# A change to a kernel

A Trainium2 kernel in Tile. Each change is traced through the code before it is run; then its result is given, and at the end why.

## The inputs

From the reference program:

~~~python
D_MODEL = 1024
BATCH = 1
SEQ = 1024
DEPTH = 1
DEC_BATCH = 1
DEC_SEQ = 32
PAST_LEN = 1024
CHUNK = 64
D_ATT = D_MODEL // 2
D_SSM = D_MODEL // 2
D_MIX = D_ATT + D_SSM
N_HEADS = D_ATT // 64
HEAD_DIM = 64
SSM_GROUP = 16
N_SSM_GROUPS = D_SSM // SSM_GROUP
STATE_DIM = 64
Q_BLOCK = 128
EPS = 1e-6
D_IN = 4 * D_ATT + 2 * D_SSM
kernel_name = 'hymba_s5_stickbreaking_stream_step'
~~~

The reference program's inputs, by name, type and shape:

~~~text
x_prompt: float32 [1, 1024, 1024]
x_sample: float32 [1, 32, 1024]
cache_k: float32 [1, 1, 1024, 8, 64]
cache_v: float32 [1, 1, 1024, 8, 64]
state_ssm_re: float32 [1, 1, 32, 64]
state_ssm_im: float32 [1, 1, 32, 64]
ln_g: float32 [1, 1024]
w_in: float32 [1, 1024, 3072]
ssm_a_re: float32 [1, 32, 64]
ssm_a_im: float32 [1, 32, 64]
ssm_log_dt: float32 [1, 32]
ssm_b_re: float32 [1, 32, 64, 16]
ssm_b_im: float32 [1, 32, 64, 16]
ssm_c_re: float32 [1, 32, 16, 64]
ssm_c_im: float32 [1, 32, 16, 64]
ssm_d: float32 [1, 512]
w_glu: float32 [1, 512, 512]
b_glu: float32 [1, 512]
g_att: float32 [1, 512]
g_ssm: float32 [1, 512]
w_out: float32 [1, 1024, 1024]
final_g: float32 [1024]
~~~

## The kernel

This version passes the check below. Parts that the changes do not touch are left out, as marked.

~~~python
import math
from contextlib import ExitStack
import concourse.bass as bass
import concourse.tile as tile
from concourse import mybir
from concourse._compat import with_exitstack
F32 = mybir.dt.float32
F32R = mybir.dt.float32r
BF = mybir.dt.bfloat16
I32 = mybir.dt.int32
AF = mybir.ActivationFunctionType
OP = mybir.AluOpType
D = 1024
TP = 1024
TS = 32
T = TP + TS
H = 8
KT = D // 128
EPS = 1e-6
TC = [(0, 256), (256, 384), (640, 416)]
NM = 416
NCH = 133
NB = 134
NK = 25
RSS = 47
RSW = 60
LEAD = 1
WARM = 9
SQP = ()
SQD = 0
WL = {1: ((1, slice(0, 1)),), 2: ((0, slice(1, 3)), (1, slice(1, 3))), 4: ((0, slice(3, 8)),), 5: ((1, slice(3, 8)),)}
PREP = [("w", 1, slice(0, 1)), ("x", 1), ("w", 0, slice(1, 3)), ("w", 1, slice(1, 3)), ("x", 2), ("p", 3), ("s", 0), ("x", 3), ("w", 0, slice(3, 5)), ("p", 3), ("x", 4), ("w", 1, slice(3, 5)), ("s", 1), ("p", 4), ("x", 5), ("w", 0, slice(5, 8)), ("s", 2), ("p", 5), ("x", 6), ("w", 1, slice(5, 8)), ("x", 7), ("l", 4), ("l", 5), ("p", 60), ("s", 3), ("s", 4), ("s", 5), ("s", 6), ("s", 7)]
PST = 44
TMB = 2
WDVE = 8
OY = 2000.0
OZ = 3000.0
PUT = 1
WAIT = {'md': (0, 0, 4, 2), 'Tm': (10, 14, 7, 8), 'ud': (1, 1, 2, 5), 'ul': (2, 1, 1, 1), 'yd': (1, 2, 2, 2), 'yj': (5, 0, 2, 3), 'W': (5, 2, 1, 1), 'U': (8, 6, 3, 10), 'b': (2, 1, 1, 1), 'S': (1, 1, 1, 1), 'V': (1, 1, 1, 1), 'glu': (11, 11, 10), 'T': (1, 1, 1, 1), 'y': (17, 10, 16, 14), 'gate': (10, 10, 10, 11)}
MAGIC = 12582912.0
TURN = 6.2831845
NEG = -1e30
CW = 1057
RATIO = (2.15, 1.2, 1.35, 1.05, 1.6, 0.7, 1.55, 0.95)
LAG = 2
GPW = (128, 256, 384, 512, 640, 896, 1024)
ST = 2
DY = 1800.0
WY = 500.0
WSTEP = {(1, 1): 0, (2, 1): 256, (2, 5): 512}
DEC = [(2, 1, 3), (3, 0, 1)]
EARLY = (0,)
ORDER = [f"{n}{m}" for n in "us" for m in range(4)] + [f"g{p}" for p in EARLY] + ["q0", "k0", "v0"]
# ... lines 54 to 59 left out
def hymba_step(ctx, tc, xT, xn, w_in, ln_g, kcT, vc, w_glu, b_glu, w_out, g_att, g_ssm, final_g,
# ... lines 61 to 63 left out
    const = ctx.enter_context(tc.tile_pool(name="const", bufs=1))
    big = ctx.enter_context(tc.tile_pool(name="big", bufs=1))
    wst = ctx.enter_context(tc.tile_pool(name="wst", bufs=2))
    dram = ctx.enter_context(tc.tile_pool(name="dram", bufs=1, space=bass.MemoryType.DRAM))
    psum = ctx.enter_context(tc.tile_pool(name="psum", bufs=1, space=bass.MemoryType.PSUM))
    ctx.enter_context(tc.manual_schedule())
    def pt(tag, n):
        return psum.tile([128, 512], F32, name=tag, tag=tag, bufs=n)
    def p_pj():
        return pt("pj", 2)
    def p_z():
        return pt("z", 2)
    def p_tr():
        return pt("tr", 2)
    def p_pv():
        return pt("pv", 2)
    def act(out, in_, f=AF.Copy, **kw):
        nc.scalar.activation(out, in_, f, **kw)
    def tt(out, a, b, op, eng=None):
        (eng or nc.vector).tensor_tensor(out, a, b, op)
    def ts(out, a, s1, s2, o1, o2=None, eng=None):
        if o2 is None:
            (eng or nc.vector).tensor_scalar(out, a, s1, None, o1)
        else:
            (eng or nc.vector).tensor_scalar(out, a, s1, s2, o1, o2)
    lng = const.tile([128, KT], F32, name="lng")
    xh = big.tile([128, KT, T], F32R, name="xh")
    xl = big.tile([128, KT, T], F32R, name="xl")
    raw_t, hi_t, lo_t = {}, {}, {}
    NWC = 24
    def w_load(ci):
        r = wst.tile([128, KT // 2, 128], F32, name="w_raw")
        nc.scalar.dma_start(r, w_in[ci // 2][:, KT // 2 * (ci % 2):KT // 2 * (ci % 2 + 1)])
        raw_t[ci] = r
    def w_split(ci, eng=None):
        if ci % 2 == 0:
            hi_t[ci // 2] = wst.tile([128, KT, 128], F32R, name="w_hi")
            lo_t[ci // 2] = wst.tile([128, KT, 128], F32R, name="w_lo")
        c = slice(KT // 2 * (ci % 2), KT // 2 * (ci % 2 + 1))
        h, l = hi_t[ci // 2][:, c], lo_t[ci // 2][:, c]
        act(h, raw_t[ci])
        tt(l, raw_t.pop(ci), h, OP.subtract, eng or nc.gpsimd)
    U0, GS0 = 0, 4
    V, QK, GA = [[ORDER.index(f"{a}{p}") for p in range(4)] for a in ("v", "q", "g")]
    ident = const.tile([128, 128], F32, name="ident")
    identb = const.tile([128, 128], BF, name="identb")
    maskb = const.tile([128, 160], BF, name="maskb")
    ones = const.tile([128, 1], F32, name="ones")
    nc.vector.memset(ones, 1.0)
    mhalf = const.tile([128, 1], F32, name="mhalf")
    nc.vector.memset(mhalf, -0.5)
    gatt = const.tile([128, 4], F32, name="gatt")
    gssm = const.tile([128, 4], F32, name="gssm")
    bglu = const.tile([128, 4], F32, name="bglu")
    rsA = const.tile([128, 9], F32, name="rsA")
    rsS = const.tile([128, 9], F32, name="rsS")
    Q = {}
    def open_pair0():
        p0 = ctx.enter_context(tc.tile_pool(name="p0", bufs=1))
        Q["A"] = p0.tile([128, TP], F32R, name="qA")
        Q["K"] = p0.tile([128, TP], F32R, name="kA")
        qB[0] = p0.tile([128, TP], F32R, name="qB0")
        kB[0] = p0.tile([128, TP], F32R, name="kB0")
        Q["KL"] = p0.tile([128, TP], F32R, name="kLA")
        kL[0] = p0.tile([128, TP], F32R, name="kL0")
        nc.gpsimd.memset(Q["KL"][64:128].bitcast(F32), 0.0)
        nc.gpsimd.memset(kL[0][0:64].bitcast(F32), 0.0)
        vS[0] = p0.tile([128, 8, 256], F32R, name="vS0")
        for nm in ("BDh", "BDl"):
            Q[nm] = p0.tile([128, 4, 128], F32R, name=nm)
            nc.gpsimd.memset(Q[nm].bitcast(F32), 0.0)
        Q["KSh"] = p0.tile([128, 4, TS], F32R, name="KSh")
        Q["KSl"] = p0.tile([128, 4, TS], F32R, name="KSl")
        Q["p"] = p0
    qB, kB, kL, vS = {}, {}, {}, {}
    kvst = ctx.enter_context(tc.tile_pool(name="kvst", bufs=2))
    ssm_d = dram.tile([128, 4, T], F32, name="ssm_d")
    att_d = dram.tile([128, 4, T], F32, name="att_d")
    gs_d = dram.tile([128, 4, T], F32, name="gs_d")
    tga_d = dram.tile([128, 4, T], F32, name="tga_d")
    yp_d = dram.tile([T, D], F32, name="yp_d")
    vs_d = dram.tile([TS, 4, 128], F32, name="vs_d")
    def rsqrt(out, src, inv_n, t1, t2):
        g = nc.gpsimd
        ts(t1, src, inv_n, EPS, OP.mult, OP.add, g)
        tt(out, t1, mhalf[:t1.shape[0]].to_broadcast(list(t1.shape)), OP.pow, g)
        tt(t2, out, out, OP.mult, g)
        tt(t2, t2, t1, OP.mult, g)
        ts(t2, t2, -0.5, 1.5, OP.mult, OP.add, g)
        tt(out, out, t2, OP.mult, g)
    def sums(rs, sq):
        pp = p_tr()
        s_, a_, b_ = rsc, rst[:, 0], rst[:, 1]
        nc.vector.memset(s_, 1.0)
        for b in range(9):
            n = min(128, T - 128 * b)
            nc.tensor.matmul(pp[:n, b:b + 1], sq[:, 128 * b:128 * b + n], ones,
                             start=True, stop=True)
        nc.vector.tensor_copy(s_[:, 0:8], pp[:, 0:8])
        nc.vector.tensor_copy(s_[0:TS, 8:9], pp[0:TS, 8:9])
        rsqrt(rs, s_, 1.0 / 512, a_, b_)
    s2 = ExitStack()
    ss = s2.enter_context(tc.tile_pool(name="ss", bufs=1))
    pin = ss.tile([128, 3, 16], F32, name="pin")
    mds = [dram.tile([256, 128], F32, name=f"md{i}") for i in range(2)]
    zz = ss.tile([128, 128], F32, name="zz", tag="WT")
    nc.vector.memset(zz, 0.0)
    xTr = xT.rearrange("(k p) t -> p k t", p=128)
    rsx = const.tile([128, T], F32, name="rsx")
    xin = tc.tile_pool(name="xin", bufs=1, side="right")
    xp = xin.__enter__()
    def x_split(k, c=slice(0, T)):
        act(xh[:, k, c], xr[k][:, c], scale=lng[:, k:k + 1])
        nc.vector.scalar_tensor_tensor(xl[:, k, c], xr[k][:, c], lng[:, k:k + 1], xh[:, k, c], OP.mult, OP.subtract)
    def x_sq(k):
        act(xr[k], xr[k], AF.Square)
        if 0 < k < 4:
            tt(xr[0], xr[0], xr[k], OP.add, nc.gpsimd)
        elif k > 4:
            tt(xr[4], xr[4], xr[k], OP.add)
        if k == 7:
            tt(xr[0], xr[0], xr[4], OP.add)
    rsc = const.tile([128, 9], F32, name="rsc")
    rst = const.tile([128, 2, 9], F32, name="rst")
    def x_rs():
# ... lines 189 to 197 left out
        for i, (t0, n) in enumerate(TC):
# ... lines 199 to 203 left out
            act(rsx[:, t0:t0 + n], pb[:, :n])
            done.add(f"rs{i}")
            yield 3 if i == 0 else 1
    def blk(b):
        return min(128, T - 128 * b), slice(128 * b, min(T, 128 * b + 128))
    w01 = [ss.tile([128, KT, 128], F32, name="w01", tag="U", bufs=2) for _ in range(2)]
    def w01_load(c, k, eng=None):
        (eng or nc.sync).dma_start(w01[c][:, k], w_in[c][:, k])
    def w01_split(c, k):
        act(hi_t[c][:, k], w01[c][:, k])
        tt(lo_t[c][:, k], w01[c][:, k], hi_t[c][:, k], OP.subtract)
    P = ss.tile([128, 24, 16], F32, name="P")
    PW = ss.tile([128, 2, 16, 9], F32, name="PW")
    n_p = [0]
    def pv():
        n_p[0] += 1
        return P[:, n_p[0] - 1]
    def stt(out, a, sc, b_, o1, o2):
        nc.vector.scalar_tensor_tensor(out, a, sc, b_, o1, o2)
    def exp_(out, x, t1, t2):
# ... lines 224 to 240 left out
        ki = ss.tile([128, 16], I32, name="ki")
# ... lines 242 to 246 left out
    are, aim, ldt = pin[:, 0], pin[:, 1], pin[:, 2]
    dt, mag, ang, fr, fi, w1, w2, w3, phi, den, x1, x2, sn, cs_, ar1 = [pv() for _ in range(15)]
    def params_a():
        nc.gpsimd.memset(PW[:, 0, :, 0:1], 1.0)
        nc.gpsimd.memset(PW[:, 1, :, 0:1], 0.0)
        yield from exp_(dt, ldt, w1, w2)
        tt(ang, aim, dt, OP.mult)
        yield
# ... lines 255 to 269 left out
        yield
        yield from exp_(mag, w3, w1, w2)
        for src in (mag, m8, m8):
            tt(m8, src, src, OP.mult)
# ... lines 274 to 285 left out
    def some(n):
        for _ in range(n):
            next(pa, None)
    xr = [xp.tile([128, T], F32, name=f"xr{k}") for k in range(KT)]
    for c in range(2):
        hi_t[c] = wst.tile([128, KT, 128], F32R, name="w_hi")
        lo_t[c] = wst.tile([128, KT, 128], F32R, name="w_lo")
# ... lines 293 to 308 left out
    cst = ss.tile([128, 160], F32, name="cst", tag="V", bufs=2)
# ... lines 310 to 321 left out
    for o in PREP:
# ... lines 323 to 330 left out
        else:
            w_load(o[1])
    tasks, done = [], set()
    now = [0]
    def spawn(g):
        tasks.append([0, g])
    def tick():
        now[0] += 1
        for t in list(tasks):
            w = t[0]
            if (w not in done) if isinstance(w, str) else (w > now[0]):
                continue
            try:
                w = next(t[1])
            except StopIteration:
                tasks.remove(t)
                continue
            t[0] = w if isinstance(w, str) else now[0] + w
    def p_c():
        n_b[0] += 1
        return p_pv() if n_b[0] % 3 == 2 else p_pj()
    def after(f, m):
        if m >= 0:
            yield f"{f}{m}"
    n_b = [0]
    later = []
    def run_later():
        for f in list(later):
            f[0] -= 1
            if f[0] <= 0:
                later.remove(f)
                f[1]()
# ... lines 363 to 406 left out
    def put(dst, src):
        later.append([PUT, lambda: nc.sync.dma_start(dst, src)])
    def scaled(i, t0, n, ps, st):
        o = st.tile([128, NM], F32, name="kv_out")
        tt(o[:, :n], ps[:, :n], rsx[:, t0:t0 + n], OP.mult)
        return o
    def flush():
        while later:
            run_later()
# ... lines 416 to 449 left out
    def split_v(p, st):
        def evac(i, t0, n, ps):
            vo = scaled(i, t0, n, ps, st)
            put(vT_out[p * 128:(p + 1) * 128, t0:t0 + n], vo[:, :n])
            def fin():
# ... lines 455 to 463 left out
                if m < n:
                    e = pp[0:TS, nb * 128:(nb + 1) * 128]
                    vn = st.tile([128, NM], F32, name="kv_out")
# ... lines 467 to 470 left out
    def silu(i, t0, n, ps, st, dst):
        zo = scaled(i, t0, n, ps, st)
        sg = st.tile([128, NM], F32, name="kv_out")
        act(sg[:, :n], zo[:, :n], AF.Sigmoid)
        tt(sg[:, :n], sg[:, :n], zo[:, :n], OP.mult)
        put(dst[:, t0:t0 + n], sg[:, :n])
    def ga_evac(p, st):
        def evac(i, t0, n, ps):
            silu(i, t0, n, ps, st, tga_d[:, p])
        return evac
    def stack_v(dst, src):
        for hh in range(2):
            act(dst[:, :, 192 * hh:192 * hh + 64], src[:, :, 64 * hh:64 * hh + 64])
        for hh in range(2):
            tt(dst[:, :, 64 + 64 * hh:128 + 64 * hh], src[:, :, 64 * hh:64 * hh + 64],
               dst[:, :, 192 * hh:192 * hh + 64], OP.subtract)
    def drain(g):
        for _ in g:
            pass
    with ExitStack() as s1:
        Y1 = {}
        def open_y1():
            nc.vector.tensor_copy(identb, ident)
            nc.vector.tensor_copy(maskb, cst)
            xin.__exit__(None, None, None)
            y1 = s1.enter_context(tc.tile_pool(name="y1", bufs=1, side="right"))
            Y1["y"] = y1.tile([128, 4, T], F32, name="y_nat")
            Y1["p"] = y1
            done.add("open")
        h0t = ss.tile([128, 2, 16], F32, name="h0t")
        nc.sync.dma_start(h0t, h0)
        bm = ss.tile([128, 2, 16, 16], F32, name="bm", tag="Y")
        nc.sync.dma_start(bm, bmat)
        dst = ss.tile([128, 32], F32, name="dst")
        nc.sync.dma_start(dst, dsk)
        kidx = ss.tile([128, NK], F32, name="kidx")
        nc.sync.dma_start(kidx, consts_in[:, 288:288 + NK])
        gp = nc.gpsimd
        hpi = ss.tile([128, 1], F32, name="hpi")
        nc.vector.memset(hpi, math.pi / 2)
        def sincos(s_out, c_out, u, t1):
            act(s_out, u, AF.Sin, scale=TURN)
            stt(t1, u, -1.0, u, OP.mult, OP.min)
            act(c_out, t1, AF.Sin, scale=TURN, bias=hpi)
        def cms(ore, oim, ar, ai, br, bi, t, eng=None, conj=False):
            for o, a, b, c, d, f in ((ore, ar, br, ai, bi, conj), (oim, ar, bi, ai, br, not conj)):
                tt(o, a, b, OP.mult, eng)
                yield
                tt(t, c, d, OP.mult, eng)
                yield
                tt(o, o, t, OP.add if f else OP.subtract, eng)
                yield
        def cm(*a):
            for _ in cms(*a):
                pass
        def cmw(out, a, s, b, t):
            n = out.shape[1] // 2
            tt(t, s, b[:, n:3 * n], OP.mult)
            yield
            tt(out, a, b[:, 0:2 * n], OP.mult)
            yield
            tt(out, out, t, OP.add)
            yield
        def cmr(out, a, b, t, conj=False):
            r = [a[:, i:i + 1].to_broadcast(list(b.shape)) for i in range(2)]
            tt(t, r[1], b[:, ::-1], OP.mult)
            yield
            tt(out, r[0], b, OP.mult)
            yield
            for i in range(2):
                tt(out[:, i], out[:, i], t[:, i], OP.add if conj == (i == 0) else OP.subtract)
                yield
        bb = ss.tile([128, 2, 16, 16], F32, name="bb")
        fin = ss.tile([128, 4, 16], F32, name="fin")
        def params_b():
            tt(x1, are, are, OP.mult)
            tt(x2, aim, aim, OP.mult)
            tt(den, x1, x2, OP.add)
            nc.vector.reciprocal(den, den)
            sincos(sn, cs_, phi, x1)
            tt(PW[:, 0, :, 1], mag, cs_, OP.mult)
            tt(PW[:, 1, :, 1], mag, sn, OP.mult)
        def params_c():
            t9 = ss.tile([128, 16, 8], F32, name="t9", tag="Ms")
            for s in (1, 2, 4):
                br = PW[:, 0, :, s:s + 1].to_broadcast([128, 16, s])
                bi = PW[:, 1, :, s:s + 1].to_broadcast([128, 16, s])
                cm(PW[:, 0, :, s + 1:2 * s + 1], PW[:, 1, :, s + 1:2 * s + 1],
                   PW[:, 0, :, 1:s + 1], PW[:, 1, :, 1:s + 1], br, bi, t9[:, :, :s])
        def params_d():
            yield "pb"
            ai1 = PW[:, 1, :, 1]
            ts(ar1, PW[:, 0, :, 1], -1.0, None, OP.add)
            tt(x1, ar1, are, OP.mult)
            tt(x2, ai1, aim, OP.mult)
            tt(sn, ai1, are, OP.mult)
            tt(cs_, ar1, aim, OP.mult)
            tt(x1, x1, x2, OP.add)
            tt(x2, sn, cs_, OP.subtract)
            tt(fr, x1, den, OP.mult)
            tt(fi, x2, den, OP.mult)
            tb = ss.tile([128, 16, 16], F32, name="tb", tag="tW")
            frb = fr[:, :, None].to_broadcast([128, 16, 16])
            fib = fi[:, :, None].to_broadcast([128, 16, 16])
            for _ in cms(bb[:, 0], bb[:, 1], bm[:, 0], bm[:, 1], frb, fib, tb):
                yield 1
            done.add("pd")
        M = {m: {} for m in range(4)}
        RT = ss.tile([128, 2, 16, NK], F32, name="RT")
        def angles():
            u = ss.tile([128, 16, NK], F32, name="ang_u", tag="E")
            v = ss.tile([128, 16, NK], F32, name="ang_v", tag="W")
            sb = [128, 16, NK]
            kb = kidx[:, None, :].to_broadcast(sb)
            yield "pa"
            tt(v, kb, p8[:, :, None].to_broadcast(sb), OP.mult)
            yield 1
            ts(v, v, MAGIC, MAGIC, OP.add, OP.subtract)
            yield 1
            tt(u, kb, ph[:, :, None].to_broadcast(sb), OP.mult)
            yield 1
            tt(u, u, v, OP.subtract)
            yield 1
            tt(v, kb, pl[:, :, None].to_broadcast(sb), OP.mult)
            yield 1
            tt(u, u, v, OP.add)
            yield 1
            ts(u, u, 0.5, -0.5, OP.min, OP.max)
            yield 1
            sincos(RT[:, 1], RT[:, 0], u, v)
            params_b()
            done.add("pb")
            yield 2
            params_c()
            done.add("pc")
        def s_tables(m):
            z = M[m]
            g = slice(4 * m, 4 * m + 4)
            yield from after("V", m - 1)
            yield from after("T", m - 1)
            cb = ss.tile([128, 2, 4, 32], F32, name="cb")
            nc.sync.dma_start(cb, cbd[:, :, g])
            cv = ss.tile([128, 3, 4, 16], F32, name="cv")
            nc.sync.dma_start(cv[:, 0:2], cvec[:, :, g])
            ts(cb[:, 1], cb[:, 1], -1.0, None, OP.mult, None, gp)
            ts(cv[:, 1], cv[:, 1], -1.0, None, OP.mult, None, gp)
            gp.tensor_copy(cv[:, 2], cv[:, 0])
            yield "pc"
            Pm = ss.tile([128, 5, 4, 9], F32, name="Pm")
            act(Pm[:, 0:2], PW[:, 0:1, g].to_broadcast([128, 2, 4, 9]))
            act(Pm[:, 2], PW[:, 1, g], scale=-1.0)
            act(Pm[:, 3], PW[:, 1, g])
            act(Pm[:, 4], PW[:, 1, g], scale=-1.0)
            sh = [128, 8, 8, 16]
            def two(t, i, c=None):
                a = t[:, i:i + 2].rearrange("p r q k -> p (r q) k")
                return (a if c is None else a[:, :, c][:, :, ::-1])[..., None].to_broadcast(sh)
            def three(t):
                return t.rearrange("p r q c -> p (r q) c")[:, :, None, :].to_broadcast([128, 12, 8, 16])
            yield "pd"
            Bm = ss.tile([128, 3, 4, 16], F32, name="Bm")
            act(Bm[:, 0:2], bb[:, :, g])
            act(Bm[:, 2], bb[:, 0, g])
            W = ss.tile([128, 2, 4, 8, 16], F32, name="W")
            t = ss.tile([128, 8, 8, 16], F32, name="tW")
            for _ in cmw(W.rearrange("p r q j c -> p (r q) j c"), two(Pm, 0, slice(0, 8)),
                         two(Pm, 2, slice(0, 8)), three(Bm), t):
                yield 1
            z.update(cb=cb, W=W)
            done.add(f"W{m}")
            FT = ss.tile([128, 3, 4, 8], F32, name="FT")
            act(FT[:, 0:2], RT[:, 0:1, g, 16:24].to_broadcast([128, 2, 4, 8]))
            act(FT[:, 2], RT[:, 1, g, 16:24], scale=-1.0)
            NR = ss.tile([128, 2, 4, 16], F32, name="NR")
            act(NR, RT[:, :, g, 0:16])
            if m == 0:
                yield "rs2"
            yield from after("S", m - 2)
            rot = z["rot"] = ss.tile([128, 2, 4, NB], F32, name="rot", bufs=2)
            ro = rot.rearrange("p r q n -> p (r q) n")[:, :, 0:128].rearrange("p q (a b) -> p q a b", b=16)
            s4 = [128, 4, 8, 16]
            for r, f in ((0, FT[:, 2]), (1, RT[:, 1, g, 16:24])):
                tt(t[:, 4 * r:4 * r + 4], f[..., None].to_broadcast(s4),
                   RT[:, 1 - r, g, None, 0:16].to_broadcast(s4), OP.mult)
                yield 1
            tt(ro, two(FT, 0), NR.rearrange("p r q k -> p (r q) k")[:, :, None, :].to_broadcast(sh), OP.mult)
            yield 1
            tt(ro, ro, t, OP.add)
            yield 1
            act(rot[:, :, :, 128], RT[:, :, g, 24])
            act(rot[:, :, :, 129:NB], RT[:, :, g, 0:5])
            dec = z["dec"] = ss.tile([128, 4, NB], F32, name="dec", bufs=2)
            act(dec, m8[:, g][:, :, None].to_broadcast([128, 4, NB]))
            gp.memset(dec[:, :, 0:1], 0.0)
            gp.memset(dec[:, :, 129:130], 0.0)
            done.add(f"rot{m}")
            yield from after("Y", m - 2)
            V = z["V"] = ss.tile([128, 2, 4, 8, 16], F32, name="V", bufs=2)
            for _ in cmw(V.rearrange("p r q j c -> p (r q) j c"), two(Pm, 0, slice(1, 9)),
                         two(Pm, 3, slice(1, 9)), three(cv), t):
                yield 1
            done.add(f"V{m}")
        def s_mats(m):
            z = M[m]
            yield f"W{m}"
            yield WAIT["W"][m]
            yield from after("B", m - 1)
            W, cb = z["W"], z["cb"]
            WT = ss.tile([128, 2, 4, 128], F32, name="WT")
            for r in range(2):
                pp = p_tr()
                for a in range(4):
                    nc.tensor.transpose(pp[:, a * 128:(a + 1) * 128],
                                        W[:, r, a].rearrange("p j c -> p (j c)"), ident)
                act(WT[:, r], pp.rearrange("p (a b) -> p a b", a=4))
                yield 1
            pm = p_tr()
            for a in range(4):
                o = pm[:, a * 32:(a + 1) * 32]
                nc.tensor.matmul(o, W[:, 0, a].rearrange("p j c -> p (j c)"), cb[:, 0, a],
                                 start=True, stop=False)
                nc.tensor.matmul(o, W[:, 1, a].rearrange("p j c -> p (j c)"), cb[:, 1, a],
                                 start=False, stop=True)
            Ms = ss.tile([128, 16, 8], F32, name="Ms")
            act(Ms, pm[:, :128].rearrange("p (g c) -> p c g", c=16))
            yield 1
            dd = ss.tile([128, 16, 8], F32, name="dd")
            rr = slice(96, 128)
            tt(dd[rr], ident[rr, 112:128][:, :, None].to_broadcast([32, 16, 8]),
               dst[rr, 8 * m:8 * m + 8][:, None, :].to_broadcast([32, 16, 8]), OP.mult)
            tt(Ms[rr], Ms[rr], dd[rr], OP.add)
            md = mds[m % 2]
            if WAIT["md"][m]:
                yield WAIT["md"][m]
            nc.sync.dma_start(md[0:128], Ms.rearrange("p c g -> p (c g)"))
            z["WT"] = WT
            done.add(f"T{m}")
            yield from after("Y", m - TMB)
            yield "open"
            Tm = Y1["p"].tile([128, 8, 128], F32, name="Tm", bufs=TMB)
            if WAIT["Tm"][m]:
                yield WAIT["Tm"][m]
            nc.sync.dma_start(Tm, bass.AP(tensor=md.tensor, offset=md.offset,
                                          ap=[[2048, 8], [128, 16], [2048, 8], [1, 128]]))
            z["Tm"] = Tm
            done.add(f"M{m}")
        def u_store(m, uj):
            if WAIT["ud"][m]:
                yield WAIT["ud"][m]
            UD[m] = dram.tile([8, 128, NCH], F32, name="ud", bufs=4)
            nc.sync.dma_start(UD[m].rearrange("j p n -> p j n"), uj)
            done.add(f"u{m}")
        def u_raw(m):
            uj = ss.tile([128, 8, NCH], F32, name="uj", bufs=2)
            def scale(i, t0, n):
                yield f"rs{i}"
                for o, r, c in parts(t0, n):
                    tt(uj[:, :, o], uj[:, :, o], jn(rsx[:, c]), OP.mult)
                if i == 2:
                    yield from u_store(m, uj)
            def evac(i, t0, n, ps):
                if i == 0:
                    nc.gpsimd.memset(uj[:, :, 128:129], 0.0)
                for o, r, c in parts(t0, n):
                    act(uj[:, :, o], jn(ps[:, r]))
                spawn(scale(i, t0, n))
            return evac
        def parts(t0, n):
            mm = min(n, TP - t0)
            return [(slice(c, c + (e - a) // 8), slice(a, e), slice(t0 + a, t0 + e))
                    for a, e, c in ((0, mm, t0 // 8), (mm, n, 129)) if e > a]
        def jn(a):
            return a.rearrange("p (n j) -> p j n", j=8)
        def u_evac(m):
            uj = None
            def evac(i, t0, n, ps):
                nonlocal uj
                if i == 0:
                    uj = ss.tile([128, 8, NCH], F32, name="uj", bufs=2)
                    nc.gpsimd.memset(uj[:, :, 128:129], 0.0)
                for o, r, c in parts(t0, n):
                    tt(uj[:, :, o], jn(ps[:, r]), jn(rsx[:, c]), OP.mult)
                if i == 2:
                    spawn(u_store(m, uj))
            return evac
        UD = {}
        def u_load(m):
            yield f"u{m}"
            yield from after("Y", m - 2)
            yield WAIT["ul"][m]
            U = ss.tile([128, 8, NCH], F32, name="U", bufs=2)
            nc.sync.dma_start(U, UD[m].rearrange("j (c g) n -> (j c) g n", g=8))
            M[m]["U"] = U
            done.add(f"U{m}")
        def s_states(m):
            z = M[m]
            yield f"U{m}"
            yield WAIT["U"][m]
            yield f"T{m}"
            yield WAIT["T"][m]
            yield from after("Y", m - 2)
            U, WT, rot, dec = z["U"], z["WT"], z["rot"], z["dec"]
            yield "open"
            b = Y1["p"].tile([128, 2, 4, NB], F32, name="bst", bufs=2)
            for a in range(4):
                pb = p_tr()
                for r in range(2):
                    for g2 in range(2):
                        nc.tensor.matmul(pb[g2 * 64:g2 * 64 + 64, r * NCH:(r + 1) * NCH],
                                         WT[:, r, a, g2 * 64:g2 * 64 + 64], U[:, 2 * a + g2],
                                         start=True, stop=True)
                act(b[:, :, a, 1:NB], pb[:, :2 * NCH].rearrange("p (r n) -> p r n", r=2))
                yield 1
            done.add(f"B{m}")
            yield from after("S", m - 1)
            E = ss.tile([128, 2, 4, NB], F32, name="E")
            t = ss.tile([128, 2, 4, NB], F32, name="st_t")
            n1 = slice(1, NB)
            gp.memset(E[:, :, :, 0:1], 0.0)
            yield f"rot{m}"
            yield WAIT["b"][m]
            for _ in cmr(E[..., n1], rot[..., n1], b[..., n1], t[..., n1], True):
                yield 1
            nc.vector.tensor_copy(E[:, :, :, 129], h0t[:, :, 4 * m:4 * m + 4])
            for r in range(2):
                nc.vector.tensor_tensor_scan(E[:, r].rearrange("p a n -> p (a n)"),
                                             dec.rearrange("p a n -> p (a n)"),
                                             E[:, r].rearrange("p a n -> p (a n)"), 0.0,
                                             OP.mult, OP.add)
                yield 1
            for _ in cmr(b, rot, E, t):
                yield 1
            f4 = fin.rearrange("p (s r) g -> p s r g", r=2)
            for i_, n in ((0, 128), (1, 133)):
                act(f4[:, i_, :, 4 * m:4 * m + 4], b[:, :, :, n])
            z["S"] = b
            done.add(f"S{m}")
        def s_out(m):
            z = M[m]
            yield f"S{m}"
            yield f"V{m}"
            yield f"M{m}"
            yield WAIT["S"][m]
            U, Tm, V, S = z["U"], z["Tm"], z["V"], z["S"]
            Tg = Tm.rearrange("p i (c g) -> p (i c) g", g=8)
            Y = ss.tile([128, 8, NCH], F32, name="Y")
            Yv = Y.rearrange("p (a h) n -> p h a n", h=2)
            for a0 in (0, 2):
                py = [p_z(), p_z()]
                for a in (a0, a0 + 1):
                    o = [py[g2][:, (a - a0) * NCH:(a - a0 + 1) * NCH] for g2 in range(2)]
                    for g2 in range(2):
                        nc.tensor.matmul(o[g2], Tg[:, :, 2 * a + g2], U[:, 2 * a + g2], start=True, stop=False)
                    if a == 0:
                        yield WAIT["V"][m]
                    for g2 in range(2):
                        r = slice(64 * g2, 64 * g2 + 64)
                        for ri in range(2):
                            nc.tensor.matmul(o[g2], V[r, ri, a].rearrange("p i c -> p (i c)"),
                                             S[r, ri, a, 0:NCH], start=False, stop=(ri == 1))
                for g2 in range(2):
                    act(Yv[:, g2, a0:a0 + 2], py[g2][:, :2 * NCH].rearrange("p (g n) -> p g n", g=2),
                        AF.Gelu_apprx_tanh)
                yield 1
            yd = dram.tile([128, 8, NCH], F32, name="yd", bufs=2)
            if WAIT["yd"][m]:
                yield WAIT["yd"][m]
            nc.sync.dma_start(yd, Y)
            if WAIT["yj"][m]:
                yield WAIT["yj"][m]
            yj = ss.tile([128, 8, NCH], F32, name="yj", tag="uj", bufs=2)
            nc.sync.dma_start(yj, yd.rearrange("(i c) g n -> (c g) i n", c=16))
            done.add(f"Y{m}")
            yield WAIT["y"][m]
            act(Y1["y"][:, m, 0:TP].rearrange("p (n i) -> p i n", i=8), yj[:, ::-1, 0:128])
            act(Y1["y"][:, m, TP:T].rearrange("p (n i) -> p i n", i=8), yj[:, ::-1, 129:133])
            done.add(f"y{m}")
        def gs_evac(m):
            def evac(i, t0, n, ps):
                put(gs_d[:, m, t0:t0 + n], scaled(i, t0, n, ps, kvst)[:, :n])
            return evac
        ev = {}
        def at_step(slot, k, f, *a):
            ev.setdefault((slot, k), []).append((f, a))
        def slot(i, g):
            for k, _ in enumerate(g):
                tick()
                for f, a in ev.pop((i + k // 24, k % 24), []):
                    f(*a)
            assert not [e for e in ev if e[0] == i], ev
        at_step(RSS // 24, RSS % 24, spawn, x_rs())
        at_step(PST // 24, PST % 24, spawn, angles())
        at_step(PST // 24, PST % 24, spawn, params_d())
        done.add("pa")
        at_step(2, 14, open_y1)
        at_step(0, 23, spawn, s_tables(0))
        for m in range(4):
            at_step(m + 1, 0, spawn, u_load(m))
            at_step(m + 1, 0, spawn, s_mats(m))
            at_step(m + 1, 1, spawn, s_states(m))
            if m < 3:
                at_step(m + 2, 0, spawn, s_tables(m + 1))
            at_step(m + 2, 0, spawn, s_out(m))
        def open_glu():
            yield "y3"
            nc.sync.dma_start(st_out, fin)
            s2.close()
            open_pair0()
            gl = s1.enter_context(tc.tile_pool(name="gl", bufs=1, side="right"))
            G["p"] = gl
            Y1["sq"] = gl.tile([128, T], F32, name="sqS")
            G["h"] = gl.tile([128, 4, 512], F32R, name="wgh")
            G["l"] = gl.tile([128, 4, 512], F32R, name="wgl")
            ra = gl.tile([128, 3, 512], F32, name="wgra", tag="yh")
            rb = gl.tile([128, 1, 512], F32, name="wgrb", tag="yl")
            nc.sync.dma_start(ra, w_glu[:, 0:3])
            nc.sync.dma_start(rb, w_glu[:, 3:4])
            yield 10
            for k in range(4):
                r = ra[:, k] if k < 3 else rb[:, 0]
                act(G["h"][:, k], r)
                tt(G["l"][:, k], r, G["h"][:, k], OP.subtract)
                yield 1
            done.add("G")
        def lag(m):
            f = u_evac(m)
            def g(i, *a):
                yield f"rs{i}"
                yield f"u{m - 2}"
                f(i, *a)
            return lambda *a: spawn(g(*a))
        G = {}
        YH = {}
        def glu_y(i):
            t0, n = TC[i]
            gl = G["p"]
            yh = gl.tile([128, 4, NM], F32R, name="yh")
            yl = gl.tile([128, 4, NM], F32R, name="yl")
            act(yh[:, :, :n], Y1["y"][:, :, t0:t0 + n])
            tt(yl[:, :, :n], Y1["y"][:, :, t0:t0 + n], yh[:, :, :n], OP.subtract)
            YH[i] = yh, yl
        def glu(i):
            yield "G" if i == 0 else f"glu{i - 1}"
            glu_y(i)
            yield WAIT["glu"][i]
            t0, n = TC[i]
            yh, yl = YH[i]
            for m in range(4):
                ps = p_z()
                for k in range(4):
                    for f, (a, b) in enumerate(((G["h"], yh), (G["h"], yl), (G["l"], yh))):
                        nc.tensor.matmul(ps[:, :n], a[:, k, m * 128:(m + 1) * 128], b[:, k, :n],
                                         start=(k == 0 and f == 0), stop=(k == 3 and f == 2))
                sg = G["p"].tile([128, NM], F32, name="sg", bufs=2)
                act(sg[:, :n], ps[:, :n], AF.Sigmoid, bias=bglu[:, m:m + 1])
                yv = Y1["y"][:, m, t0:t0 + n]
                tt(yv, yv, sg[:, :n], OP.mult)
                sq = Y1["sq"][:, t0:t0 + n]
                if m == 0:
                    act(sq, yv, AF.Square)
                else:
                    act(sg[:, :n], yv, AF.Square)
                    tt(sq, sq, sg[:, :n], OP.add, nc.gpsimd)
                yield 2
            done.add(f"glu{i}")
        tg = {}
        def gate_load(m):
            tg[m] = G["p"].tile([128, T], F32, name="gs", tag=("yl", "yh")[m % 2])
            nc.sync.dma_start(tg[m], gs_d[:, m])
        def ssm_gate():
            yield "glu2"
            gate_load(0)
            gate_load(1)
            yield 3
            for m in range(4):
                yv = Y1["y"][:, m]
                nc.vector.scalar_tensor_tensor(yv, yv, gssm[:, m:m + 1], tg[m], OP.mult, OP.mult)
                sg = Y1["p"].tile([128, T], F32, name="sgs", tag="bst", bufs=2)
                act(sg, tg[m], AF.Sigmoid)
                tt(yv, yv, sg, OP.mult, gp)
                put(ssm_d[:, m], yv)
                if m < 2:
                    gate_load(m + 2)
                yield WAIT["gate"][m]
            sums(rsS, Y1["sq"])
        at_step(6, 0, spawn, open_glu())
        for i in range(3):
            at_step(6, 0, spawn, glu(i))
        at_step(6, 0, spawn, ssm_gate())
        def until(f):
            while f not in done:
                assert tasks
                tick()
        b0 = iter((p_z, p_z, p_pv, p_pj, p_pj, p_pv))
        slot(0, proj_first([u_raw(0), u_raw(1)], [lambda: next(b0)()] * 2))
        b2 = iter((p_z, p_z, p_pv))
        slot(2, proj(U0 + 2, lag(2), lambda: next(b2)()))
        slot(3, proj(U0 + 3, lag(3), p_c))
        for m in range(4):
            slot(4 + m, proj(GS0 + m, gs_evac(m), p_c))
        for n, p in enumerate(EARLY):
            slot(8 + n, proj(GA[p], ga_evac(p, kvst), p_c))
        until("G")
        n = 8 + len(EARLY)
        slot(n, proj(QK[0], split_q(0, kvst)))
        slot(n + 1, proj(QK[0] + 1, split_k(0, kvst)))
        slot(n + 2, proj(V[0], split_v(0, kvst)))
        while tasks:
            tick()
        flush()
    p1 = ctx.enter_context(tc.tile_pool(name="p1", bufs=1))
    Q["sqA"] = p1.tile([128, T], F32, name="sqA")
    s3 = ctx.enter_context(ExitStack())
    at = s3.enter_context(tc.tile_pool(name="at", bufs=1))
    qB[1] = at.tile([128, TP], F32R, name="qB1")
    kB[1] = at.tile([128, TP], F32R, name="kB1")
    kL[1] = at.tile([128, TP], F32R, name="kL1")
    nc.gpsimd.memset(kL[1][0:64].bitcast(F32), 0.0)
    vS[1] = at.tile([128, 8, 256], F32R, name="vS1")
    NC_ = 2
    cbuf = [at.tile([128, CW], F32, name=f"cb{i}") for i in range(NC_)]
    for c in cbuf:
        nc.vector.memset(c[:, CW - 1:CW], 1.0)
    n_c = [0]
    attT = {}
    flags = set()
    ratio = [1.0]
    attS = at.tile([128, 4, TS], F32, name="attS")
    SC = 1.0 / 8.0
    def z_tile(mms, width, dst, mask):
        ps = p_z()
        for i, (a, b, nn) in enumerate(mms):
            nc.tensor.matmul(ps[:, :nn], a, b, start=(i == 0), stop=(i == len(mms) - 1 and mask is None))
        if mask is not None:
            nc.tensor.matmul(ps[:, width - mask.shape[1]:width], identb, mask, start=False, stop=True)
        act(dst[0], ps[:, :width], AF.Sigmoid, scale=-SC)
        act(dst[1], ps[:, :width], AF.Sigmoid, scale=SC)
    def beta(n):
        if n <= 512:
            return at.tile([128, 512], F32, name="betaS", bufs=2)
        return at.tile([128, CW - 1], F32, name="betaL", bufs=4)
    def c_tile():
        n_c[0] += 1
        return cbuf[n_c[0] % NC_]
    def s1_unit(p, h, j, out):
        q = Q["A"] if h == 0 else qB[p % 2]
        k = Q["K"] if h == 0 else kB[p % 2]
        kl = Q["KL"] if h == 0 else kL[p % 2]
        nm = 256 * (j + 1)
        fin = None
        for t in (2 * j, 2 * j + 1):
            n = 128 * (t + 1)
            c, be = c_tile(), beta(n if t % 2 else n + 128)
            out.append(be)
            o = CW - 1 - n
            qs = slice(128 * t, 128 * t + 128)
            for s0 in range(0, nm, 512):
                e = min(s0 + 512, max(n, s0 + 256))
                w = min(e, n) - s0
                mms = [(q[:, qs], k[:, s0:e], e - s0), (q[:, qs], kl[:, s0:e], e - s0)]
                z_tile(mms, w, (c[:, o + s0:o + s0 + w], be[:, s0:s0 + w]),
                       maskb[:, 0:128] if s0 + w == n else None)
                if fin is not None:
                    s1_fin(*fin)
                    fin = None
                yield 2 * (e - s0 + 6) / 2.4 + 55
            fin = c, be, n
        s1_fin(*fin)
    def s1_fin(c, be, n):
        o = CW - 1 - n
        cc = c[:, o:CW - 1]
        nc.vector.tensor_tensor_scan(cc[:, ::-1], cc[:, ::-1], cc[:, ::-1], 1.0, OP.mult, OP.bypass)
        tt(be[:, :n], be[:, :n], c[:, o + 1:CW], OP.mult, nc.gpsimd if n in GPW else None)
    st_q = []
    def run_st(n=1):
        for f in st_q:
            f[0] -= n
        while st_q and st_q[0][0] <= 0:
            st_q.pop(0)[1]()
    pvq = []
    n_g = [0, 0]
    n_w = [0]
    def pop_pv():
        _, c, f = pvq.pop(0)
        f()
        return c
    def push_pv(ids, cost, f):
        pvq.append((min(ids), cost, f))
        c = 0.0
        while len(pvq) > LAG:
            c += pop_pv()
        return c
    def w_tiles():
        n_w[0] += 1
        while any(i <= n_w[0] - 3 for i, _, _ in pvq):
            pop_pv()
        return (at.tile([128, 512], F32R, name="wth", bufs=3), at.tile([128, 512], F32R, name="wtl", bufs=3))
    def wt_split(pp, c0, n, nk=128):
        wh, wl = w_tiles()
        if c0:
            for w in (wh, wl):
                nc.gpsimd.memset(w[:, 0:c0].bitcast(F32), 0.0)
        act(wh[:nk, c0:n], pp[:nk, c0:n])
        tt(wl[:nk, c0:n], pp[:nk, c0:n], wh[:nk, c0:n], OP.subtract)
        return wh, wl
    def s3_unit(p, h, j, ba, bb_):
# ... lines 1077 to 1079 left out
        if h == 1:
# ... lines 1081 to 1083 left out
            tg = at.tile([128, 256], F32, name="tg", bufs=2)
            nc.sync.dma_start(tg, tga_d[:, p, 256 * j:256 * j + 256])
        def pv_mm(blocks, wh, wl):
            def f():
                if st["n"] == 0:
                    st["ps"] = p_pv()
                for kb, c0 in blocks:
                    for w in (wh, wl):
                        nc.tensor.matmul(st["ps"][:, 0:256], vs[:, kb, 128 * h:128 * h + 128], w[:, c0:c0 + 256],
                                         start=(st["n"] == 0), stop=(st["n"] == 2 * nblk - 1))
                        st["n"] += 1
                if st["n"] == 2 * nblk:
                    end()
            return f
        def end():
            if h == 0:
                attT[p, j] = at.tile([128, 256], F32, name="attT", bufs=4)
# ... lines 1101 to 1130 left out
    def chain(*gs):
        for g in gs:
            r = yield from g
        return r
    kraw = {}
    def k_load(qd, i):
        p = 2 * qd + i % 2
        kraw[i] = at.tile([128, 512], F32, name="kc_raw", bufs=2)
        nc.sync.dma_start(kraw[i], kcT[p * 128:(p + 1) * 128, 512 * (i // 2):512 * (i // 2) + 512])
    def v_load(qd, i):
        kraw[i] = at.tile([128, 2, 256], F32, name="kc_raw", bufs=2)
        if i == 4:
            nc.sync.dma_start(kraw[i][0:TS, 0], vs_d[:, 2 * qd:2 * qd + 2].rearrange("k p c -> k (p c)"))
            return
        nc.sync.dma_start(kraw[i], vc[256 * i:256 * i + 256, 256 * qd:256 * qd + 256]
                          .rearrange("(b k) c -> k b c", k=128))
    def decode_s1(qd, out):
        c, be = c_tile(), beta(CW - 1)
        out.append(be)
        sp = {}
        def split(i):
            sp[i] = w_tiles()
            kr = kraw.pop(i)
            act(sp[i][0], kr)
            tt(sp[i][1], kr, sp[i][0], OP.subtract)
            if i < 2:
                k_load(qd, i + 2)
            else:
                v_load(qd, i - 2)
# ... lines 1160 to 1183 left out
    def decode_s3(qd, be):
        st = {"n": 0}
        def mm(blocks, wh, wl, vh, vl, nk, last=False):
            def f():
# ... lines 1188 to 1195 left out
                if last:
                    R = kvst.tile([128, NM], F32, name="kv_out")
# ... lines 1198 to 1202 left out
        def end():
            pp = p_tr()
            nc.tensor.transpose(pp[0:64, 0:128], st["R"][:, 0:64], ident)
            pr = pp[0:64, 0:128].rearrange("p (a h q) -> p h a q", h=2, q=32)
            for h in range(2):
                act(attS[64 * h:64 * h + 64, 2 * qd:2 * qd + 2], pr[:, h])
            for p in (2 * qd, 2 * qd + 1):
                a = attS[:, p]
                add_sq(p, slice(TP, T), a)
                nc.vector.scalar_tensor_tensor(a, a, gatt[:, p:p + 1], tgs[:, p % 2], OP.mult, OP.mult)
                nc.sync.dma_start(att_d[:, p, TP:T], a)
            flags.add(f"dec{qd}")
        tgs = at.tile([128, 2, TS], F32, name="tgs")
# ... lines 1216 to 1244 left out
    def pipeline():
# ... lines 1246 to 1252 left out
        live = []
        def tail(u, out):
            if u[0] == "dec":
                yield from decode_s3(u[1], out[0])
            else:
                yield from s3_unit(*u, *out)
        for i, u in enumerate(units + [None, None]):
            out = []
# ... lines 1261 to 1303 left out
    def add_sq(p, c, a):
        s = Q["sqA"]
        if p == 0:
            act(s[:, c], a, AF.Square)
        else:
            t = kvst.tile([128, NM], F32, name="kv_out")
            n = c.stop - c.start
            act(t[:, :n], a, AF.Square)
            tt(s[:, c], s[:, c], t[:, :n], OP.add, nc.gpsimd)
    def flag(f):
        flags.add(f)
        yield 0.0
    def need(f):
        flush()
        yield f
# ... lines 1319 to 1348 left out
    def wout_load(k):
        if k % 4 in (1, 2):
            wr[k] = wst.tile([128, D], F32, name="wraw2", tag=("w_hi", "w_lo")[k % 4 - 1])
            nc.sync.dma_start(wr[k], w_out[:, k])
            return
        for c in range(2):
            wr[k, c] = wst.tile([128, 512], F32, name="w_raw")
            nc.sync.dma_start(wr[k, c], w_out[:, k, 512 * c:512 * c + 512])
    def wout_split(k):
        full = wr.pop(k, None)
        for c in range(2):
            cs = slice(512 * c, 512 * c + 512)
            r = full[:, cs] if full is not None else wr.pop((k, c))
            act(xh[:, k, cs], r)
            tt(xl[:, k, cs], r, xh[:, k, cs], OP.subtract, nc.gpsimd if c else None)
            yield WY
    HALF = (slice(0, 512), slice(512, 1024))
    LAST = (slice(0, 512), slice(512, 768), slice(768, 1024))
    B = {}
    def open_out():
        p0 = Q["p"]
        B["O"] = p0.tile([128, 2, 4, 128], F32, name="O", tag="kL0")
        B["x"] = [p0.tile([128, D], F32, name=f"x{i}", tag=t) for i, t in enumerate(("qB0", "kB0"))]
    def open_x():
        x = Q["p"].tile([128, 2, D], F32, name="x23", tag="vS0")
        B["x"] += [x[:, 0], x[:, 1]]
    def o_load(d, b, B=B, i=None):
        n, tsl = blk(b)
        i = b if i is None else i
        nc.sync.dma_start(B["O"][:, i % 2, :, :n], d[:, :, tsl])
    def x_load_(d, b, B=B, i=None):
        n, tsl = blk(b)
        i = b if i is None else i
        nc.sync.dma_start(B["x"][i % 4][:n], d[tsl])
    def out_split(b, B=B, i=None):
        n, _ = blk(b)
        i = b if i is None else i
        o, S = B["O"][:, i % 2, :, :n], B["S"][i % 2]
        h, l = (S[:, 0], S[:, 1]) if n == 128 else (S[:, 0, :, 0:n], S[:, 0, :, n:2 * n])
        act(h, o)
        tt(l, o, h, OP.subtract)
    def out_half(br, rs, b, bank, B=B, i=None):
# ... lines 1391 to 1393 left out
        for cs in HALF if n == 128 else LAST:
# ... lines 1395 to 1410 left out
            if br and n < 128:
                t = wst.tile([128, 512], F32, name="w_raw")
                act(t[:n, :m], ps[n:2 * n, :m])
                nc.vector.scalar_tensor_tensor(o, t[:n, :m], r, o, OP.mult, OP.add)
    def piece(t, c0):
        n = t.shape[2]
        cs = slice(c0, c0 + n)
        for k, e in ((0, None), (2, nc.gpsimd)):
            act(xh[:, 4 + k:6 + k, cs], t[:, k:k + 2])
            tt(xl[:, 4 + k:6 + k, cs], t[:, k:k + 2], xh[:, 4 + k:6 + k, cs], OP.subtract, e)
    def piece_load(c0, n, tag):
        t = wst.tile([128, 4, n], F32, name="wraw4", tag=tag)
        nc.sync.dma_start(t, w_out[:, 4:8, c0:c0 + n])
        wr[c0] = t, c0
    def wout_pre():
        for c0, n, tag in ((0, 256, "w_hi"), (256, 256, "w_lo"), (512, 128, "w_raw"), (640, 128, "w_raw")):
            piece_load(c0, n, tag)
        yield 0.0
    def wout_step(i, k):
        if i:
            out_early()
        if (i, k) in WSTEP:
            piece(*wr.pop(WSTEP[i, k]))
    def out_early():
        if "S1_2" in flags and "O" not in B:
            open_out()
            for i in range(2):
                o_load(ssm_d, order[i], B, i)
                x_load_(xn, order[i], B, i)
    def wout_ssm():
        out_early()
        yield OY
        piece_load(768, 256, "w_hi")
        B["S"] = [wst.tile([128, 2, 4, 128], F32R, name=f"S{i}", tag=t) for i, t in ((0, "w_hi"), (1, "w_lo"))]
        out_split(order[0], B, 0)
        yield OZ
    order = (6, 7, 0, 1, 4, 5, 2, 3, 8)
    def ssm_half():
        for i, b in enumerate(order):
# ... lines 1450 to 1455 left out
            for k, c in enumerate(out_half(1, rsS, b, p_pj, B, i)):
# ... lines 1457 to 1461 left out
                if k == 3:
# ... lines 1463 to 1468 left out
                    if i < 4:
                        yield from wout_split(i)
                    if i < 3:
                        wout_load(i + 1)
        ssm_store(8)
    def ssm_store(i):
        n, tsl = blk(order[i])
        nc.sync.dma_start(yp_d[tsl], B["x"][i % 4][:n])
    def gate(p, **kw):
        return [] if p in EARLY else [proj(GA[p], ga_evac(p, kvst), **kw)]
    def qk(p, **kw):
        return [need(f"A{p - 1}"), proj(QK[p], split_q(p, kvst)), proj(QK[p] + 1, split_k(p, kvst), **kw),
                flag(f"qkv{p}")]
# ... lines 1482 to 1495 left out
    with ExitStack() as s4:
        ou = s4.enter_context(tc.tile_pool(name="ou", bufs=1))
        gf = ou.tile([128, D], F32, name="gf")
        C = {"O": Q["p"].tile([128, 2, 4, 128], F32, name="O", tag="qA"),
             "S": [Q["p"].tile([128, 2, 4, 128], F32R, name="S0", tag="kA"),
                   ou.tile([128, 2, 4, 128], F32R, name="S1")],
             "x": [ou.tile([128, D], F32, name=f"x{i}") for i in range(4)]}
        def loads(i):
            o_load(att_d, order[i], C, i)
            x_load_(yp_d, order[i], C, i)
        def norm_sum(i):
            b = order[i]
            n, tsl = blk(b)
            pp = p_tr()
            nc.tensor.matmul(pp[:n, 0:1], Q["sqA"][:, tsl], ones, start=True, stop=True)
            nc.vector.tensor_copy(rsc[:n, b:b + 1], pp[:n, 0:1])
            rsqrt(rsA[:n, b:b + 1], rsc[:n, b:b + 1], 1.0 / 512, rst[:n, 0, b:b + 1], rst[:n, 1, b:b + 1])
        R = {}
        def norm(i, c):
            n, _ = blk(order[i])
            pieces = HALF if n == 128 else LAST
            if c == 0:
                R[i] = ou.tile([128, 4], F32, name="s2_", bufs=2)
# ... lines 1519 to 1521 left out
            sq = ou.tile([128, 512], F32, name="sqy", bufs=2)
# ... lines 1523 to 1536 left out
        def scale(i, cs=slice(0, D)):
            n, _ = blk(order[i])
            y = C["x"][i % 4][:n, cs]
            nc.vector.scalar_tensor_tensor(y, y, R[i][:n, 1:2], gf[:n, cs], OP.mult, OP.mult)
        def store(i, cs=slice(0, D)):
            n, tsl = blk(order[i])
            nc.sync.dma_start(y_out[tsl, cs], C["x"][i % 4][:n, cs])
        n_o = [0]
        def bank():
            n_o[0] += 1
            return p_z() if n_o[0] % 2 else p_pj()
# ... lines 1548 to 1594 left out
def _layout(i):
    import numpy as np
    f = np.float32
    A = {k: np.asarray(v) for k, v in i.items()}
# ... lines 1599 to 1637 left out
_OUTS = [("y_out", (T, D)), ("kT_out", (512, T)), ("vT_out", (512, T)), ("st_out", (128, 4, 16))]
def kernel(**inputs):
    import numpy as np
    import concourse.bacc as bacc
    from concourse.bass_utils import run_bass_kernel_spmd
    nc = bacc.Bacc("TRN2", target_bir_lowering=False, num_devices=1)
    arrays, args = {}, []
    for name, a in _layout(inputs).items():
        a = np.ascontiguousarray(a)
        arrays[f"in_{name}"] = a
        args.append(nc.dram_tensor(f"in_{name}", a.shape, mybir.dt.from_np(a.dtype), kind="ExternalInput").ap())
    for name, shape in _OUTS:
        args.append(nc.dram_tensor(name, shape, F32, kind="ExternalOutput").ap())
# ... lines 1651 to 1661 left out
~~~

## The check

Each version is built for the chip and then run in the instruction-level simulator with its race detector on. The run must end, and the outputs must be finite and agree with the reference within bounds. A version can fail by a data race, a semaphore race, a deadlock, NaN or inf, wrong values, a read of memory that it has not written, or a refusal by the build. The simulator fills memory that was never written with NaN and refuses most reads of bytes that still belong to an earlier tile. Tile gives a tile its slot at its first write; tiles of one tag take their slots in the order in which the code first writes them, while other ready work may be reordered; a deadlock over slots is found when the kernel is built. The race detector takes semaphore waits and drains, with what follows from them, as order. Queue order serves between TensorE's matmuls and transposes, except in the row-tile case below; on another engine it does not order a compute instruction's write after an earlier compute instruction's read, whatever the distance. It also counts as data races, when nothing orders them, two engines on one PSUM bank and 32-partition quadrant, reads included; two matmuls from different row tiles of one tiling mode into one bank and quadrant; and two Pool instructions in which different Q7 cores both read or both write the same 16 partitions, the cores being counted from each operand's start partition. A wait on an engine's compute instruction covers its earlier compute instructions. Most reads of SBUF or PSUM bytes last written under another tensor's name are refused, padding included.

## Change 1, to the kernel above

~~~diff
--- before.py
+++ after.py
@@ -717,8 +717,11 @@
         def u_store(m, uj):
             if WAIT["ud"][m]:
                 yield WAIT["ud"][m]
-            UD[m] = dram.tile([8, 128, NCH], F32, name="ud", bufs=4)
-            nc.sync.dma_start(UD[m].rearrange("j p n -> p j n"), uj)
+            yield from after("Y", m - 2)
+            U = ss.tile([128, 8, NCH], F32, name="U", bufs=2)
+            for j in range(8):
+                nc.sync.dma_start(U[16 * j:16 * j + 16], uj[:, j])
+            M[m]["U"] = U
             done.add(f"u{m}")
         def u_raw(m):
             uj = ss.tile([128, 8, NCH], F32, name="uj", bufs=2)
@@ -753,18 +756,9 @@
                 if i == 2:
                     spawn(u_store(m, uj))
             return evac
-        UD = {}
-        def u_load(m):
-            yield f"u{m}"
-            yield from after("Y", m - 2)
-            yield WAIT["ul"][m]
-            U = ss.tile([128, 8, NCH], F32, name="U", bufs=2)
-            nc.sync.dma_start(U, UD[m].rearrange("j (c g) n -> (j c) g n", g=8))
-            M[m]["U"] = U
-            done.add(f"U{m}")
         def s_states(m):
             z = M[m]
-            yield f"U{m}"
+            yield f"u{m}"
             yield WAIT["U"][m]
             yield f"T{m}"
             yield WAIT["T"][m]
@@ -832,14 +826,11 @@
                     act(Yv[:, g2, a0:a0 + 2], py[g2][:, :2 * NCH].rearrange("p (g n) -> p g n", g=2),
                         AF.Gelu_apprx_tanh)
                 yield 1
-            yd = dram.tile([128, 8, NCH], F32, name="yd", bufs=2)
             if WAIT["yd"][m]:
                 yield WAIT["yd"][m]
-            nc.sync.dma_start(yd, Y)
-            if WAIT["yj"][m]:
-                yield WAIT["yj"][m]
-            yj = ss.tile([128, 8, NCH], F32, name="yj", tag="uj", bufs=2)
-            nc.sync.dma_start(yj, yd.rearrange("(i c) g n -> (c g) i n", c=16))
+            yj = ss.tile([128, 8, NCH], F32, name="yj")
+            for i in range(8):
+                nc.sync.dma_start(yj[:, i], Y[16 * i:16 * i + 16])
             done.add(f"Y{m}")
             yield WAIT["y"][m]
             act(Y1["y"][:, m, 0:TP].rearrange("p (n i) -> p i n", i=8), yj[:, ::-1, 0:128])
@@ -865,7 +856,6 @@
         at_step(2, 14, open_y1)
         at_step(0, 23, spawn, s_tables(0))
         for m in range(4):
-            at_step(m + 1, 0, spawn, u_load(m))
             at_step(m + 1, 0, spawn, s_mats(m))
             at_step(m + 1, 1, spawn, s_states(m))
             if m < 3:
~~~

### Trace

**1. Hunks.**
- `u_store`: the DRAM tile `ud` and its store go. In come a wait on `Y{m-2}`, `U` (tag `U`, bufs 2), eight SBUF-to-SBUF DMAs `U[16j:16j+16] <- uj[:, j]`, and `M[m]["U"]`.
- `u_load` and `UD` go, with flag `U{m}` and `WAIT["ul"]`.
- `s_states` waits on `u{m}`.
- `s_out`: `yd` and `WAIT["yj"]` go. `yj` gets its own tag `yj`, bufs 1 (before: tag `uj`, bufs 2), filled by eight DMAs `yj[:, i] <- Y[16i:16i+16]`.
- The spawn of `u_load` goes.

**2. Does the first permutation hold?** Before, `UD[j,p,n] = uj[p,j,n]`, read as `"j (c g) n -> (j c) g n"`, so `U[16j+c, g, n] = uj[8c+g, j, n]`. Now the destination is [16, 8, 133] and the source [128, 133]. Both have 17024 elements. In flat order, destination (c, g, n) meets source partition 8c+g, element n. For j=0, row c=1, g=2 takes partition 10. For j=3 the destination is partitions 48 to 63, and for j=7 it is 112 to 127. The results are identical.

**3. The second permutation.** Before, `yj[8c+g, i, n] = Y[16i+c, g, n]`. Now `Y[16i:16i+16]` is [16, 8, 133] against `yj[:, i]` of [128, 133]. At i=7, c=15, g=7, source partition 127 goes to destination partition 127. All eight i are written with all 133 columns, so the later reads `yj[:, ::-1, 0:128]` and `129:133` find written bytes.

**4. Are the operands legal?** The two sides differ in shape. The kept DMA into `Tm` ([128, 8, 128] from an AP of [8, 16, 8, 128]) already pairs unequal shapes of equal count, so the printed code shows that equal shape is not demanded. The Trainium skill's DMA page warns that an SBUF side takes its partition from dim 0 only. Here both sides step partitions only in dim 0: 16 rows on one side, 128 on the other. Later dims stay within a row (1064 or 133 elements). Runs are 532 bytes, so descriptor counts are small.

**5. Does the growth fit?** `yj` adds 8·133·4 = 4256 bytes per partition to `ss`. With 32-byte padding:
- `const`, from `lng` to `rst`: 5792.
- `big`: 2·33792 = 67584.
- `wst`: 4096 + 8192 + 8192 = 20480.
- `kvst`: 3328.
- `ss` before, counted by tag: pin 192, WT 4096, U 8512, P 1536, PW 1152, ki 64, V 8192, h0t 128, Y 4256, dst 128, kidx 128, hpi 32, bb 2048, fin 256, Ms 512, tW 4096, RT 3200, E 4288, W 4096, cb 1024, cv 768, Pm 736, Bm 768, FT 384, NR 512, rot 8576, dec 4288, dd 512, uj 8512, st_t 4288. The sum is 77280; after, 81536.
- Right side: `xin` 33792, later `y1` 16896 + 8192 + 8576 = 33664.

With `ss` and `xin` open the sum is 5792 + 67584 + 20480 + 3328 + 81536 + 33792 = 212512. The SBUF page gives 224 KiB less 16 KiB, about 208 KiB. It fits with about 300 bytes left, on the printed tiles.

**6. Is `U` ready and its slot free?** Tag `U` first holds the two `w01` tiles, which `w01_split` reads for the last time in the preparation. U0 and U1 follow after `rs2`, with no wait on Y. U2 comes after `Y0`, U3 after `Y1`, and their predecessors' readers, the matmuls of `s_out`, are issued before those flags. `M[m]["U"]` is set before `done.add(f"u{m}")`, and `s_states` yields on that flag. The removed `U{m}` has no other printed waiter.

**7. Can the new wait close a cycle?** `u_store(2)` keeps uj2 until `Y0`. uj3 needs the other `uj` slot, from uj1, whose DMAs wait on no Y. `lag(3)` waits for `u1`, `lag(2)` for `u0`. `s_out(0)` and `s_out(1)` need nothing of u2 or u3. With `yj` off the `uj` tag, yj0 no longer needs uj2's slot, which itself waits for Y0. That cycle is absent.

**8. Does one `yj` slot suffice?** Approximate ticks, taking 24 steps per slot: angles start at 44, `pd` ≈58, `W0` ≈61, `T0` ≈69, `B0` ≈74, `S0` ≈86. Then `s_out(0)` issues yj0 at ≈91, and its reads come 17 ticks later, ≈108. `S1` ≈97 gives yj1 at ≈103. So yj1's first write is traced before yj0's last reads. Does that lock?

**9. The yj1 case.** The SP queue would stand at yj1's first DMA until the two ACT copies of yj0 finish. A deadlock needs those copies, or an ACT instruction ahead of them, to depend on an SP DMA queued after yj1. In ticks 103 to 108 those later DMAs are the rest of yj1, `U3`, `md` for m=3 and a `put`. U3 is consumed by `s_states(3)` after `WAIT["U"][3]` = 10, so ≈114. Tm3 follows at ≈113. `kv_out` has two slots and only the first evacuation or so of the gs projection falls in the span. ACT work there comes from tables, weight loads and the `Ms` copy; the cb and cv loads for m=3 precede yj1 (≈96). Nothing printed makes ACT wait on the stalled tail, so the copies run and release the slot. `proj` is left out, so its exact ticks stay unseen.

**10. Later trips.** yj2 is issued at ≈116 against yj1's reads at ≈113; yj3 at ≈135 against ≈132. Order is natural, or at worst the same short stall. y3 precedes `s2.close()`, so `yj` does not outlive `ss`.

**11. Races.** Every new access is on a named tile: vector-written `uj`, ACT-written `Y`, DMA-written `U` and `yj`. Tile tracks these and issues the completion waits. The two DRAM hops that went carried only their own dependencies. The eight DMAs of a group write disjoint partitions or rows, so their mutual order is of no account. The gpsimd zero in column 128 of `uj` precedes the copies.

**12. Weighing.** The permutations agree and the flags remain acyclic. The riskiest new access is yj1's first write into the single `yj` slot, closed by `act(Y1["y"][:, m, 0:TP]...` for m=0, which awaits nothing behind it on SP. The margin of about 300 bytes is the second risk. The forecast is a pass.

Verdict before the run: it passes the check (chance of passing: 66 in 100).

### Result

The version passed the check.

## Why change 1 passed

A near version deadlocked:

~~~text
DeadlockException: Deadlock detected!
Tile yj_1064 (needed by I-1065, InstDMACopy from kernel.py::831) is waiting for a slot of tag 'uj' of pool 'ss' (bufs=2); all of that tag's slots are held by uj_652, uj_851.
If the tiles on a line above must be live at the same time, raise bufs= for their tag or give some of them another tag.
  line 1639, in kernel: with tile.TileContext(nc) as tc:
~~~

From that version to this one:

~~~diff
--- before.py
+++ after.py
@@ -720,5 +720,6 @@
             yield from after("Y", m - 2)
             U = ss.tile([128, 8, NCH], F32, name="U", bufs=2)
-            nc.sync.dma_start(U.rearrange("(j c) g n -> j c g n", c=16), uj.rearrange("(c g) j n -> j c g n", g=8))
+            for j in range(8):
+                nc.sync.dma_start(U[16 * j:16 * j + 16], uj[:, j])
             M[m]["U"] = U
             done.add(f"u{m}")
@@ -828,6 +829,7 @@
             if WAIT["yd"][m]:
                 yield WAIT["yd"][m]
-            yj = ss.tile([128, 8, NCH], F32, name="yj", tag="uj", bufs=2)
-            nc.sync.dma_start(yj.rearrange("(c g) i n -> i c g n", g=8), Y.rearrange("(i c) g n -> i c g n", c=16))
+            yj = ss.tile([128, 8, NCH], F32, name="yj")
+            for i in range(8):
+                nc.sync.dma_start(yj[:, i], Y[16 * i:16 * i + 16])
             done.add(f"Y{m}")
             yield WAIT["y"][m]
~~~

The easiest place to break is the `uj` slot ring. `u_store(m)` now yields `after("Y", m - 2)` before the DMAs that read `uj`. So uj2 is read only after `done.add("Y0")`, and uj3 only after `Y1`. `done.add(f"Y{m}")` is called only after `s_out` has issued its write to `yj`.

The near version kept `tag="uj", bufs=2` for that `yj`. Its message says `yj_1064` waits for a slot of tag `uj`, both held by `uj_652` and `uj_851`. These are most likely uj2 and uj3, since uj0 and uj1 are read with no wait on Y; the message does not name m. The first `yj` then needs a slot whose reader is issued behind it on `nc.sync`.

This version writes `yj = ss.tile([128, 8, NCH], F32, name="yj")`, a tag of its own, so `yj` never waits on a `uj` tile. The split into eight DMAs per group has no part in a slot message.

The kernel before the change shared the tag safely: its `u_store` wrote `uj` to the DRAM tile `ud` without waiting on Y, and only `u_load` waited.

The rule is in the code and the message: a tile gets no slot while all of its tag's slots are held by tiles that still await reads issued behind it.

On a chip. No chip run of this version is shown, and a pass in the simulator leaves that open.

The trace in hindsight. The forecast was right. Step 7 decided it: "yj0 no longer needs uj2's slot, which itself waits for Y0", which is the cycle the near version met. The recount gives `ss` 77280 bytes before and 81536 after, a sum of 212512 with `ss` and `xin` open against about 212,800. The pass settles the doubts that the `yj` growth fits, that one `yj` slot causes no deadlock and that the unequal DMA shapes build. Steps 8 to 10 rested on estimated ticks with `proj` left out, step 6 on the preparation lines that read `w01`, and step 5 on printed tiles only.

To carry over. When a DRAM hop is removed and the read of a staging tile is moved behind a later stage's flag, check whether that stage must first write a tile of the same tag; if so, the slots can lock.
